# A change to a kernel

A Trainium2 kernel in Tile. Each change is traced through the code before it is run; then its result is given, and at the end why.

## The reference

~~~python
import numpy as np
def setup_inputs():
    batch, m, k, n = 16, 512, 1024, 768
    return {
        "x": np.random.randn(batch, m, k).astype(np.float32),
        "weight": np.random.randn(k, n).astype(np.float32),
        "gamma": np.ones(n, dtype=np.float32),
        "beta": np.zeros(n, dtype=np.float32),
        "eps": np.float32(1e-5),
    }
def reference(x: np.ndarray, weight: np.ndarray, gamma: np.ndarray,
              beta: np.ndarray, eps: float) -> np.ndarray:
    y = np.matmul(x, weight)
    mean = np.mean(y, axis=(0, 1), keepdims=True)
    var = np.var(y, axis=(0, 1), keepdims=True)
    y_norm = (y - mean) / np.sqrt(var + eps)
    return (gamma * y_norm + beta).astype(np.float32)
import numpy as _np_drawn
_drawn = setup_inputs
def setup_inputs():
    _np_drawn.random.seed(243028848)
    return _drawn()
~~~

## The kernel

This version passes the check below.

~~~python
from contextlib import ExitStack
import concourse.bass as bass
import concourse.tile as tile
from concourse import bass_utils, mybir
from concourse.masks import make_identity
from concourse._compat import with_exitstack
@with_exitstack
def kernel_body(
    ctx: ExitStack,
    tc: tile.TileContext,
    x: bass.AP,
    weight: bass.AP,
    gamma: bass.AP,
    beta: bass.AP,
    eps: float,
    out: bass.AP,
):
    nc = tc.nc
    f32 = mybir.dt.float32
    bf16 = mybir.dt.bfloat16
    B, M0, K = x.shape
    Kw, N = weight.shape
    assert K == Kw
    M = B * M0
    P = 128
    assert K % P == 0 and N % P == 0
    K_T = K // P
    N_T = N // P
    M_CHUNK = 512
    M_SUB = M_CHUNK // P
    assert M % M_CHUNK == 0
    M_T = M // M_CHUNK
    x_flat = x.flatten_outer_dims()
    out_flat = out.flatten_outer_dims()
    singles = ctx.enter_context(tc.tile_pool(name="singles", bufs=1))
    xpool = ctx.enter_context(tc.tile_pool(name="xpool", bufs=2))
    xbpool = ctx.enter_context(tc.tile_pool(name="xbpool", bufs=2))
    xtpool = ctx.enter_context(tc.tile_pool(name="xtpool", bufs=2))
    ystore = ctx.enter_context(tc.tile_pool(name="ystore", bufs=1))
    onorm = ctx.enter_context(tc.tile_pool(name="onorm", bufs=3))
    opool = ctx.enter_context(tc.tile_pool(name="opool", bufs=3))
    tpsum = ctx.enter_context(tc.tile_pool(name="tpsum", bufs=2, space=bass.MemoryType.PSUM))
    ypsum = ctx.enter_context(tc.tile_pool(name="ypsum", bufs=4, space=bass.MemoryType.PSUM))
    opsumpool = ctx.enter_context(tc.tile_pool(name="opsum", bufs=2, space=bass.MemoryType.PSUM))
    w_tmp = singles.tile([P, K_T, N], f32)
    nc.sync.dma_start(w_tmp, weight.rearrange("(ko ki) n -> ki ko n", ki=P))
    w_sb = singles.tile([P, K_T, N], bf16)
    nc.vector.tensor_copy(w_sb, w_tmp)
    ident = singles.tile([P, P], bf16)
    make_identity(nc, ident)
    yT_sb = ystore.tile([P, N_T, M], bf16)
    stats_sb = singles.tile([P, N_T, M_T, 6], f32)
    for mt in range(M_T):
        m0 = mt * M_CHUNK
        x_sb = xpool.tile([P, M_SUB, K], f32, tag="x")
        nc.sync.dma_start(x_sb, x_flat[m0:m0 + M_CHUNK].rearrange("(ms mi) k -> mi ms k", mi=P))
        x_bf = xbpool.tile([P, M_SUB, K], bf16, tag="xb")
        nc.scalar.copy(x_bf, x_sb)
        xT_sb = xtpool.tile([P, K_T, M_CHUNK], bf16, tag="xt")
        for kt in range(K_T):
            psum_t = tpsum.tile([P, M_SUB, P], bf16, tag="t")
            for ms in range(M_SUB):
                nc.tensor.transpose(
                    psum_t[:, ms, :],
                    x_bf[:, ms, kt * P:(kt + 1) * P],
                    ident,
                )
            nc.scalar.copy(xT_sb[:, kt, :], psum_t)
        for nt in range(N_T):
            py = ypsum.tile([P, M_CHUNK], f32, tag="y")
            for kt in range(K_T):
                nc.tensor.matmul(
                    py,
                    w_sb[:, kt, nt * P:(nt + 1) * P],
                    xT_sb[:, kt, :],
                    start=(kt == 0),
                    stop=(kt == K_T - 1),
                )
            nc.vector.bn_stats(stats_sb[:, nt, mt, :], py)
            nc.vector.tensor_copy(yT_sb[:, nt, m0:m0 + M_CHUNK], py)
    mv_sb = singles.tile([P, N_T, 2], f32)
    for nt in range(N_T):
        nc.vector.bn_aggr(mv_sb[:, nt, :], stats_sb[:, nt, :, :])
    mean = mv_sb[:, :, 0]
    var = mv_sb[:, :, 1]
    gamma_sb = singles.tile([P, N_T], f32)
    beta_sb = singles.tile([P, N_T], f32)
    for nt in range(N_T):
        nc.sync.dma_start(gamma_sb[:, nt:nt + 1], gamma[nt * P:(nt + 1) * P, None])
        nc.sync.dma_start(beta_sb[:, nt:nt + 1], beta[nt * P:(nt + 1) * P, None])
    scale_sb = singles.tile([P, N_T], f32)
    shift_sb = singles.tile([P, N_T], f32)
    tmp = singles.tile([P, N_T], f32)
    eps_sb = singles.tile([P, 1], f32)
    nc.vector.memset(eps_sb, float(eps))
    nc.scalar.activation(tmp, var, mybir.ActivationFunctionType.Sqrt, bias=eps_sb, scale=1.0)
    nc.vector.reciprocal(scale_sb, tmp)
    nc.vector.tensor_mul(scale_sb, scale_sb, gamma_sb)
    nc.vector.tensor_mul(tmp, mean, scale_sb)
    nc.vector.tensor_sub(shift_sb, beta_sb, tmp)
    for mt in range(M_T):
        m0 = mt * M_CHUNK
        for nt in range(N_T):
            yn = onorm.tile([P, M_CHUNK], bf16, tag="yn")
            nc.scalar.activation(
                yn, yT_sb[:, nt, m0:m0 + M_CHUNK],
                mybir.ActivationFunctionType.Identity,
                bias=shift_sb[:, nt:nt + 1],
                scale=scale_sb[:, nt:nt + 1],
            )
            opsum = opsumpool.tile([P, M_SUB, P], bf16, tag="op")
            for ms in range(M_SUB):
                nc.tensor.transpose(opsum[:, ms, :], yn[:, ms * P:(ms + 1) * P], ident)
            o_sb = opool.tile([P, M_SUB, P], f32, tag="o")
            nc.vector.tensor_copy(o_sb, opsum)
            nc.sync.dma_start(
                out_flat[m0:m0 + M_CHUNK, nt * P:(nt + 1) * P].rearrange("(ms mi) n -> mi ms n", mi=P),
                o_sb,
            )
_INS = ['x', 'weight', 'gamma', 'beta', 'eps']
_OUTS = [((16, 512, 768), 'float32')]
_NUMBERS = {'eps': 9.999999747378752e-06}
def kernel(**inputs):
    import numpy as _np
    import concourse.bacc as _bacc
    import concourse.tile as _tile
    from concourse import mybir as _mybir
    from concourse.bass_utils import run_bass_kernel_spmd as _run
    nc = _bacc.Bacc("TRN2", target_bir_lowering=False, num_devices=1)
    arrays, args = {}, []
    for name in _INS:
        if name in _NUMBERS:
            args.append(_NUMBERS[name])
            continue
        a = _np.ascontiguousarray(inputs[name])
        if a.dtype.kind in "iu":
            a = a.astype(_np.int64)
        arrays[f"in_{name}_dram"] = a
        args.append(nc.dram_tensor(f"in_{name}_dram", a.shape, _mybir.dt.from_np(a.dtype), kind="ExternalInput").ap())
    for i, (shape, dtype) in enumerate(_OUTS):
        dt = _mybir.dt.from_np(_np.dtype(dtype))
        args.append(nc.dram_tensor(f"out_{i}_dram", shape, dt, kind="ExternalOutput").ap())
    with _tile.TileContext(nc) as tc:
        kernel_body(tc, *args)
    r = _run(nc, [arrays], core_ids=[0])
    got = tuple(r.results[0][f"out_{i}_dram"] for i in range(len(_OUTS)))
    return got[0]
~~~

## The check

Each version is built for the chip and then run in the instruction-level simulator with its race detector on. The run must end, and the outputs must be finite and agree with the reference within bounds. A version can fail by a data race, a semaphore race, a deadlock, NaN or inf, wrong values, a read of memory that it has not written, or a refusal by the build. The simulator fills memory that was never written with NaN and refuses most reads of bytes that still belong to an earlier tile. Tile gives a tile its slot at its first write; tiles of one tag take their slots in the order in which the code first writes them, while other ready work may be reordered; a deadlock over slots is found when the kernel is built.

## Change 1, to the kernel above

~~~diff
--- before.py
+++ after.py
@@ -18,105 +18,213 @@
     nc = tc.nc
     f32 = mybir.dt.float32
     bf16 = mybir.dt.bfloat16
+    AF = mybir.ActivationFunctionType
+    ALU = mybir.AluOpType
     B, M0, K = x.shape
     Kw, N = weight.shape
     assert K == Kw
     M = B * M0
     P = 128
-    assert K % P == 0 and N % P == 0
-    K_T = K // P
-    N_T = N // P
-    M_CHUNK = 512
-    M_SUB = M_CHUNK // P
-    assert M % M_CHUNK == 0
-    M_T = M // M_CHUNK
+    NT = N // P
+    KQ = K // 4
+    KT = K // P
+    CH = 512
+    C = M // CH
+    QR = 256
+    QT = QR // 32
+    QU = QT // 2
+    UP = 2
+    QPC = CH // QR
+    EARLY = 5
+    GA = 3
     x_flat = x.flatten_outer_dims()
     out_flat = out.flatten_outer_dims()
     singles = ctx.enter_context(tc.tile_pool(name="singles", bufs=1))
-    xpool = ctx.enter_context(tc.tile_pool(name="xpool", bufs=2))
+    stage = ctx.enter_context(tc.tile_pool(name="stage", bufs=3))
     xbpool = ctx.enter_context(tc.tile_pool(name="xbpool", bufs=2))
-    xtpool = ctx.enter_context(tc.tile_pool(name="xtpool", bufs=2))
-    ystore = ctx.enter_context(tc.tile_pool(name="ystore", bufs=1))
-    onorm = ctx.enter_context(tc.tile_pool(name="onorm", bufs=3))
-    opool = ctx.enter_context(tc.tile_pool(name="opool", bufs=3))
-    tpsum = ctx.enter_context(tc.tile_pool(name="tpsum", bufs=2, space=bass.MemoryType.PSUM))
-    ypsum = ctx.enter_context(tc.tile_pool(name="ypsum", bufs=4, space=bass.MemoryType.PSUM))
-    opsumpool = ctx.enter_context(tc.tile_pool(name="opsum", bufs=2, space=bass.MemoryType.PSUM))
-    w_tmp = singles.tile([P, K_T, N], f32)
-    nc.sync.dma_start(w_tmp, weight.rearrange("(ko ki) n -> ki ko n", ki=P))
-    w_sb = singles.tile([P, K_T, N], bf16)
-    nc.vector.tensor_copy(w_sb, w_tmp)
+    xtpool = ctx.enter_context(tc.tile_pool(name="xtpool", bufs=C - EARLY))
+    ypool = ctx.enter_context(tc.tile_pool(name="ypool", bufs=(GA * C + (NT - GA) * EARLY) + 6))
+    ypsum = ctx.enter_context(tc.tile_pool(name="ypsum", bufs=5, space=bass.MemoryType.PSUM))
+    opsum = ctx.enter_context(tc.tile_pool(name="opsum", bufs=3, space=bass.MemoryType.PSUM))
+    last = {}
+    def seq(bi):
+        ins = bi.ins
+        prev = last.get(ins.engine)
+        if prev is not None:
+            tc.add_manual_dep(
+                ins, prev,
+                mybir.DependencyInfo(mybir.DependencyClass.NoSync, mybir.DependencyReason.DATA),
+                reason="order",
+            )
+        last[ins.engine] = ins.name
+        return bi
     ident = singles.tile([P, P], bf16)
     make_identity(nc, ident)
-    yT_sb = ystore.tile([P, N_T, M], bf16)
-    stats_sb = singles.tile([P, N_T, M_T, 6], f32)
-    for mt in range(M_T):
-        m0 = mt * M_CHUNK
-        x_sb = xpool.tile([P, M_SUB, K], f32, tag="x")
-        nc.sync.dma_start(x_sb, x_flat[m0:m0 + M_CHUNK].rearrange("(ms mi) k -> mi ms k", mi=P))
-        x_bf = xbpool.tile([P, M_SUB, K], bf16, tag="xb")
-        nc.scalar.copy(x_bf, x_sb)
-        xT_sb = xtpool.tile([P, K_T, M_CHUNK], bf16, tag="xt")
-        for kt in range(K_T):
-            psum_t = tpsum.tile([P, M_SUB, P], bf16, tag="t")
-            for ms in range(M_SUB):
-                nc.tensor.transpose(
-                    psum_t[:, ms, :],
-                    x_bf[:, ms, kt * P:(kt + 1) * P],
-                    ident,
-                )
-            nc.scalar.copy(xT_sb[:, kt, :], psum_t)
-        for nt in range(N_T):
-            py = ypsum.tile([P, M_CHUNK], f32, tag="y")
-            for kt in range(K_T):
-                nc.tensor.matmul(
-                    py,
-                    w_sb[:, kt, nt * P:(nt + 1) * P],
-                    xT_sb[:, kt, :],
-                    start=(kt == 0),
-                    stop=(kt == K_T - 1),
-                )
-            nc.vector.bn_stats(stats_sb[:, nt, mt, :], py)
-            nc.vector.tensor_copy(yT_sb[:, nt, m0:m0 + M_CHUNK], py)
-    mv_sb = singles.tile([P, N_T, 2], f32)
-    for nt in range(N_T):
-        nc.vector.bn_aggr(mv_sb[:, nt, :], stats_sb[:, nt, :, :])
-    mean = mv_sb[:, :, 0]
-    var = mv_sb[:, :, 1]
-    gamma_sb = singles.tile([P, N_T], f32)
-    beta_sb = singles.tile([P, N_T], f32)
-    for nt in range(N_T):
-        nc.sync.dma_start(gamma_sb[:, nt:nt + 1], gamma[nt * P:(nt + 1) * P, None])
-        nc.sync.dma_start(beta_sb[:, nt:nt + 1], beta[nt * P:(nt + 1) * P, None])
-    scale_sb = singles.tile([P, N_T], f32)
-    shift_sb = singles.tile([P, N_T], f32)
-    tmp = singles.tile([P, N_T], f32)
     eps_sb = singles.tile([P, 1], f32)
-    nc.vector.memset(eps_sb, float(eps))
-    nc.scalar.activation(tmp, var, mybir.ActivationFunctionType.Sqrt, bias=eps_sb, scale=1.0)
-    nc.vector.reciprocal(scale_sb, tmp)
-    nc.vector.tensor_mul(scale_sb, scale_sb, gamma_sb)
-    nc.vector.tensor_mul(tmp, mean, scale_sb)
-    nc.vector.tensor_sub(shift_sb, beta_sb, tmp)
-    for mt in range(M_T):
-        m0 = mt * M_CHUNK
-        for nt in range(N_T):
-            yn = onorm.tile([P, M_CHUNK], bf16, tag="yn")
-            nc.scalar.activation(
-                yn, yT_sb[:, nt, m0:m0 + M_CHUNK],
-                mybir.ActivationFunctionType.Identity,
-                bias=shift_sb[:, nt:nt + 1],
-                scale=scale_sb[:, nt:nt + 1],
-            )
-            opsum = opsumpool.tile([P, M_SUB, P], bf16, tag="op")
-            for ms in range(M_SUB):
-                nc.tensor.transpose(opsum[:, ms, :], yn[:, ms * P:(ms + 1) * P], ident)
-            o_sb = opool.tile([P, M_SUB, P], f32, tag="o")
-            nc.vector.tensor_copy(o_sb, opsum)
-            nc.sync.dma_start(
-                out_flat[m0:m0 + M_CHUNK, nt * P:(nt + 1) * P].rearrange("(ms mi) n -> mi ms n", mi=P),
-                o_sb,
-            )
+    nc.gpsimd.memset(eps_sb, float(eps))
+    w_sb = singles.tile([P, KT, N], bf16)
+    stats = singles.tile([P, NT, C, 6], f32)
+    mv = singles.tile([P, NT, 2], f32)
+    gamma_sb = singles.tile([P, NT], f32)
+    beta_sb = singles.tile([P, NT], f32)
+    std = singles.tile([P, NT], f32)
+    scale = singles.tile([P, NT], f32)
+    tmp = singles.tile([P, NT], f32)
+    shift = singles.tile([P, NT], f32)
+    warm = singles.tile([P, 1], f32)
+    for nt in range(NT):
+        nc.gpsimd.dma_start(gamma_sb[:, nt:nt + 1], gamma[nt * P:(nt + 1) * P, None])
+        nc.gpsimd.dma_start(beta_sb[:, nt:nt + 1], beta[nt * P:(nt + 1) * P, None])
+    seq(nc.scalar.activation(warm, eps_sb, AF.Sqrt))
+    xs, xb, xT, py, y, ops, ost, wst = {}, {}, {}, {}, {}, {}, {}, {}
+    def load_w(part):
+        n0 = part * P
+        w_st = stage.tile([P, KT, P], f32, tag="st")
+        wst[part] = w_st
+        for i in range(4):
+            eng = nc.sync if i < 2 else nc.scalar
+            seq(eng.dma_start(
+                w_st[32 * i:32 * i + 32],
+                weight[KQ * i:KQ * (i + 1), n0:n0 + P].rearrange("(jj c) n -> c jj n", c=32),
+            ))
+    def cast_w(part):
+        n0 = part * P
+        seq(nc.vector.tensor_copy(w_sb[:, :, n0:n0 + P], wst.pop(part)))
+    def load_x(q):
+        x_st = stage.tile([P, QT, KQ], f32, tag="st")
+        xs[q] = x_st
+        rows = x_flat[q * QR:(q + 1) * QR].rearrange("(t r) k -> r t k", r=32)
+        for i in range(4):
+            eng = nc.sync if i < 2 else nc.scalar
+            seq(eng.dma_start(x_st[32 * i:32 * i + 32], rows[:, :, KQ * i:KQ * (i + 1)]))
+    def cast_x(q, part):
+        x_bf = xbpool.tile([P, UP, KQ, 2], bf16, tag="xb")
+        xb[q, part] = x_bf
+        seq(nc.scalar.copy(
+            x_bf.rearrange("p u k h -> p h u k"),
+            xs[q].rearrange("p (h u) k -> p h u k", h=2)[:, :, part * UP:(part + 1) * UP, :],
+        ))
+    def turn_x(q, part):
+        c, half = divmod(q, QPC)
+        if half == 0 and part == 0:
+            xT_sb = xtpool.tile([P, KT, CH], bf16, tag="xT")
+            xT[c] = xT_sb
+        src = xb.pop((q, part)).rearrange("p u k h -> p (u k h)").bitcast(f32)
+        src = src.rearrange("p (u jj c) -> p u jj c", u=UP, c=32)
+        dst = xT[c].rearrange("p jj m -> p (jj m)").bitcast(f32)
+        dst = dst.rearrange("p (jj q u r) -> p q u jj r", jj=KT, q=QPC, r=32)
+        seq(nc.vector.transpose(dst[:, half, part * UP:(part + 1) * UP], src))
+    def mm(nt, c):
+        y_ps = ypsum.tile([P, CH], f32, tag="y")
+        py[nt, c] = y_ps
+        for jj in range(KT):
+            seq(nc.tensor.matmul(
+                y_ps, w_sb[:, jj, nt * P:(nt + 1) * P], xT[c][:, jj, :],
+                start=(jj == 0), stop=(jj == KT - 1),
+            ))
+    def bn(nt, c):
+        seq(nc.vector.bn_stats(stats[:, nt, c, :], py[nt, c]))
+    def keep(nt, c):
+        y_sb = ypool.tile([P, CH], bf16, tag="y")
+        y[nt, c] = y_sb
+        seq(nc.scalar.copy(y_sb, py.pop((nt, c))))
+    def finish(nts):
+        a, b = nts[0], nts[-1] + 1
+        for nt in nts:
+            seq(nc.vector.bn_aggr(mv[:, nt, :], stats[:, nt, :, :]))
+        seq(nc.scalar.activation(std[:, a:b], mv[:, a:b, 1], AF.Sqrt, bias=eps_sb, scale=1.0))
+        seq(nc.vector.reciprocal(scale[:, a:b], std[:, a:b]))
+        seq(nc.vector.tensor_mul(scale[:, a:b], scale[:, a:b], gamma_sb[:, a:b]))
+        seq(nc.vector.tensor_mul(tmp[:, a:b], mv[:, a:b, 0], scale[:, a:b]))
+        seq(nc.vector.tensor_sub(shift[:, a:b], beta_sb[:, a:b], tmp[:, a:b]))
+    def norm(nt, c):
+        seq(nc.vector.tensor_scalar(
+            y[nt, c], y[nt, c], scale[:, nt:nt + 1], shift[:, nt:nt + 1],
+            op0=ALU.mult, op1=ALU.add,
+        ))
+    def turn_y(key, nts, m0, tiles):
+        o_ps = opsum.tile([P, tiles, len(nts), P], bf16, tag="o")
+        ops[key] = o_ps
+        for s in range(tiles):
+            c, i = divmod(m0 // P + s, CH // P)
+            half, h = divmod(i, 2)
+            for a, nt in enumerate(nts):
+                cols = y[nt, c][:, half * QR:(half + 1) * QR].rearrange("p (m h) -> p h m", h=2)[:, h]
+                seq(nc.tensor.transpose(o_ps[:, s, a, :], cols, ident))
+    def out_copy(key, part, parts, eng):
+        src = ops.pop((key, part))
+        if part == 0:
+            o_sb = stage.tile([P, parts] + list(src.shape[1:]), f32, tag="st")
+            ost[key] = o_sb
+        if eng == "act":
+            seq(nc.scalar.copy(ost[key][:, part], src))
+        else:
+            seq(nc.vector.tensor_copy(ost[key][:, part], src))
+    def store(key, nts, m0, tiles):
+        n0, n1 = nts[0] * P, (nts[-1] + 1) * P
+        seq(nc.sync.dma_start(
+            out_flat[m0:m0 + tiles * P, n0:n1].rearrange("(s p) n -> p s n", p=P),
+            ost.pop(key).rearrange("p q s a n -> p (q s) (a n)"),
+        ))
+    events = []
+    def at(t, fn, *args):
+        events.append((t, len(events), fn, args))
+    W_US, Q_US, MM_US = 1.0, 2.7, 1.75
+    t = 0.0
+    arrive = {}
+    order = [("w", 0), ("w", 1), ("w", 2), ("x", 0), ("x", 1), ("w", 3), ("w", 4), ("w", 5)]
+    order += [("x", q) for q in range(2, C * QPC)]
+    for kind, n in order:
+        if kind == "w":
+            at(t, load_w, n)
+            t += W_US
+            at(t + 2.2, cast_w, n)
+        else:
+            at(t - 3.0, load_x, n)
+            t += Q_US
+            for part in range(QU // UP):
+                at(t + 2.5 + 1.1 * part, cast_x, n, part)
+                at(t + 3.7 + 1.1 * part, turn_x, n, part)
+            arrive[n] = t + 6.0
+    pe = 0.0
+    def unit(nt, c, span):
+        nonlocal pe
+        pe = max(pe, arrive[c * QPC + QPC - 1])
+        at(pe, mm, nt, c)
+        at(pe + 1.9, bn, nt, c)
+        at(pe + 2.7, keep, nt, c)
+        pe += span
+    count = [0]
+    def outputs(nts, t0, step, tiles, parts):
+        rows = tiles * parts * P
+        for b in range(M // rows):
+            m0 = b * rows
+            tb = t0 + step * b
+            for c in range(m0 // CH, (m0 + rows) // CH):
+                for nt in nts:
+                    at(tb - 1.2, norm, nt, c)
+            key = (nts[0], b)
+            for part in range(parts):
+                ti = tb + step / parts * part
+                at(ti, turn_y, (key, part), nts, m0 + part * tiles * P, tiles)
+                eng = "act" if count[0] % 2 == 0 else "dve"
+                count[0] += 1
+                at(ti + 0.9, out_copy, key, part, parts, eng)
+            at(tb + step + 1.2, store, key, nts, m0, tiles * parts)
+    for c in range(C):
+        for nt in range(NT if c < EARLY else GA):
+            unit(nt, c, MM_US)
+    ga = list(range(GA))
+    at(pe + 1.9, finish, ga)
+    outputs(ga, pe + 6.0, 2.24, 2, 2)
+    for nt in range(GA, NT):
+        for c in range(EARLY, C):
+            unit(nt, c, MM_US + (1.3 if nt == GA else 0.45))
+        at(pe + 1.9, finish, [nt])
+        outputs([nt], pe + 7.0, 3.1 if nt < NT - 1 else 1.0, 8, 1)
+    events.sort(key=lambda e: e[:2])
+    for _, _, fn, args in events:
+        fn(*args)
 _INS = ['x', 'weight', 'gamma', 'beta', 'eps']
 _OUTS = [((16, 512, 768), 'float32')]
 _NUMBERS = {'eps': 9.999999747378752e-06}
~~~

### Trace

**Step 1. Hunks in order.**
- Constants: NT=6, KQ=256, KT=8, CH=512, C=16, QR=256, QT=8, QU=4, UP=2, QPC=2, EARLY=5, GA=3.
- Pools: `stage` bufs=3, `xbpool` 2, `xtpool` 11, `ypool` 69, PSUM `ypsum` 5 and `opsum` 3. `xpool`, `ystore`, `onorm`, `opool` and `tpsum` go.
- `seq`: a NoSync edge from each instruction to the previous one on its engine.
- Singles: `w_sb`, `stats`, `mv`, gamma and beta columns, `warm`.
- `load_w`, `load_x`: four DMAs each, two on `nc.sync` and two on `nc.scalar`, into tag "st".
- `cast_x`/`turn_x`: bf16 pairs, turned as f32 32×32 blocks on VectorE.
- `mm`, `bn`, `keep`, `finish`, `norm`, `turn_y`, `out_copy`, `store`: the rest of the work. `o_sb` also takes tag "st".
- `events`: everything is emitted in order of an estimated time.

**Step 2. Space.** Per partition, `xtpool` takes 11·8192 = 90112 bytes and `ypool` 69·1024 = 70656. The largest "st" tile is `x_st`, 8·256·4 = 8192, so `stage` takes 24576. `xbpool` takes 4096, `w_sb` 12288, `stats` 2304 and `ident` 256, with a few hundred bytes of small tiles. The sum is about 204650 bytes. The Trainium skill's SBUF page gives about 208 KiB (212992) usable, so it fits. PSUM: a y tile is 2048 bytes, an o tile 2·3·128·2 = 1536 or 8·128·2 = 2048. 5+3 is 8 banks, which fits exactly.

**Step 3. Does the contraction index agree?** `load_w` puts `weight[256i + 32jj + c]` at partition 32i+c, column block jj. `load_x` puts row 32t+r, column 256i+k at partition 32i+r. After the block turn, partition 32i+c of block jj holds column 256i+32jj+c. Both operands of the matmul carry the same K index.

**Step 4. Does the row order come back?** `cast_x` splits t as (h u) with u=4 and puts h innermost. `dst` places the pair at f32 index q·128 + 32u + r, so bf16 column 256q + 2s + h holds row 256q + 128h + s, with s = 32u+r. `turn_y` takes `"p (m h) -> p h m"` at h, with `half, h = divmod(i, 2)`, which yields row 128i + s. For i=0, 2 and 3 that gives rows 0, 256 and 384 plus s. The store view `"(s p) n -> p s n"` matches. Normal random values give an ordinary exponent in the high half, so the f32 view holds no NaN pattern. The printed lines do not show which access patterns the builder's vector transpose accepts.

**Step 5. Are the statistics complete before use?** The last unit emits `bn` at pe+1.9, then pe grows by at least 1.75, and `finish` comes at the new pe+1.9. `keep` falls at the new pe+0.95, and `norm` at pe+4.8 for the first group. All 16 chunks of each nt are therefore emitted before `bn_aggr`. Column permutation inside a chunk does not alter mean or variance.

**Step 6. The event times at the start.** By hand: `load_w(0)` 0, `load_x(0)` 3.0−3.0 = 0, `load_w(1)` 1, `load_w(2)` 2, `load_x(1)` 5.7−3.0 = 2.7. Casts: `cast_w` 0, 1, 2 at 3.2, 4.2, 5.2. `cast_x(0,0)` is at 5.7+2.5 = 8.2 and `cast_x(0,1)` at 9.3. `load_w(3)` is at 8.4. `load_x(2)` has t = 8.4+3 = 11.4, less 3.0, so about 8.4 also. `turn_x(0,0)` is at 9.4, `turn_x(0,1)` at 10.5, `cast_w(3)` at 9.4+2.2 = 11.6, and `cast_x(1,0)` at 10.9.

**Step 7. Is the early excess over three slots harmful?** w0, x0 and w1 fill the three "st" slots. `load_w(2)` needs a fourth before `cast_w(0)` is emitted. However, `cast_w(0)` is on VectorE, first in that engine's seq chain, and needs only w0's DMAs. It can run while SP and ACT wait, so w2 takes w0's slot. `load_x(1)` likewise waits for `cast_w(1)`, again on VectorE with nothing behind ACT. Emission ahead of a release is not by itself a cycle, so this stretch closes.

**Step 8. The same question at time 8.4.** The live tiles are x0, w2 and x1. w2 is freed by `cast_w(2)` on VectorE, which gives one slot. Two tiles now ask: w3 and x2. If `load_w(3)` comes first, it takes the slot, and x2 must wait for x0, x1 or w3.
- x0's last reader is `cast_x(0,1)`, issued as `seq(nc.scalar.copy(...))`, at 9.3.
- `load_x(2)` uses `eng = nc.sync if i < 2 else nc.scalar` under `seq`, so two of its DMAs stand in ACT's chain at 8.4, ahead of that copy.
- x1's readers `cast_x(1,0)` and `cast_x(1,1)` are later still on ACT.
- w3's reader `cast_w(3)` is on VectorE at 11.6, behind `turn_x(0,1)` at 10.5, which reads `xb[0,1]`, written by `cast_x(0,1)` on ACT.

Every possible release thus depends on an ACT instruction ordered after the two DMAs that need the slot.

**Step 9. Could rounding of 8.4 save it?** If x2 sorts first, it takes w2's slot and w3 waits. The holders are x0, x1 and x2, all read only by ACT casts. `load_w(3)` also has two DMAs on `nc.scalar` at 8.4, ahead of `cast_x(0,1)` at 9.3. The cycle remains in either order, and 9.3 against 8.4 is far beyond rounding.

**Step 10. Could the scheduler lift `cast_x(0,1)` over the DMAs?** `last[ins.engine] = ins.name` with `add_manual_dep(ins, prev, ...)` chains every ACT instruction, DMA issues included, so this work is not free to be reordered. The sync half of the load cannot help either, because it needs the same slot.

**Step 11. Remaining places, briefly.** `norm` works in place over identical bytes with f32 [P,1] scalars from SBUF. `keep` and `out_copy` read PSUM on ACT or VectorE, and GpSimd never touches PSUM. `eps_sb` is written by `nc.gpsimd.memset` before `warm` reads it. The 2-byte transposes write unit-step runs of 128, which the PSUM page of the Trainium skill allows.

**Step 12. Weighing.** Data layout, statistics order and space hold. The fault is the three-slot "st" tag: four tiles (x0, x1, w3, x2) are needed before `cast_x(0,1)`, and the ACT chain forbids that cast from going first. It does not depend on schedule and should be found when the kernel is built. The forecast is a deadlock over slots.

Verdict before the run: it deadlocks (chance of passing: 4 in 100).

### Result

The version deadlocked.

~~~text
DeadlockException: Deadlock detected!
Tile x_st_141 (needed by I-142, InstDMACopy from kernel.py::99) is waiting for a slot of tag 'st' of pool 'stage' (bufs=3); all of that tag's slots are held by w_st_136, x_st_111, x_st_126.
If the tiles on a line above must be live at the same time, raise bufs= for their tag or give some of them another tag.
  line 251, in kernel: with _tile.TileContext(nc) as tc:
~~~

## Trying a fix

Step 8 found this fault. `w_st_136` is w3, `x_st_111` x0 and `x_st_126` x1; `x_st_141` is x2, waiting with all three `stage` slots held. The loaders' two `nc.scalar` DMAs must leave ACT's ordered chain, so that the releasing casts can run; `nc.sync` already issues the other half.

~~~diff
--- before.py
+++ after.py
@@ -83,6 +83,5 @@
         wst[part] = w_st
         for i in range(4):
-            eng = nc.sync if i < 2 else nc.scalar
-            seq(eng.dma_start(
+            seq(nc.sync.dma_start(
                 w_st[32 * i:32 * i + 32],
                 weight[KQ * i:KQ * (i + 1), n0:n0 + P].rearrange("(jj c) n -> c jj n", c=32),
@@ -96,6 +95,5 @@
         rows = x_flat[q * QR:(q + 1) * QR].rearrange("(t r) k -> r t k", r=32)
         for i in range(4):
-            eng = nc.sync if i < 2 else nc.scalar
-            seq(eng.dma_start(x_st[32 * i:32 * i + 32], rows[:, :, KQ * i:KQ * (i + 1)]))
+            seq(nc.sync.dma_start(x_st[32 * i:32 * i + 32], rows[:, :, KQ * i:KQ * (i + 1)]))
     def cast_x(q, part):
         x_bf = xbpool.tile([P, UP, KQ, 2], bf16, tag="xb")
~~~

SP then carries only loads and stores. A waiting load needs casts of earlier tiles, and nothing ahead of those casts on ACT or VectorE needs the waiting load. The store of each `o_sb` is emitted before a third later output tile is first written, so three slots suffice there too. Space and PSUM counts stay unchanged. The remaining risk is a fault in the block transposes or views that the deadlock hid, since nothing has yet been simulated. Chance of passing: 88 in 100.

The patched version passed the check.

The run confirms that both loaders on `nc.sync` end the deadlock and that no fault lay behind it in the simulator; the patched version was not run on a chip. The patch cures the fault and gives up ACT's share in issuing the input loads. The "must leave" of the cause is too strong: `at(t - 3.0, load_x, n)` and `at(t, load_w, n)` set the emission times, and later loads are another place to mend. Neither hunk was tested alone.

## Why change 1 failed

A load that waits for a slot may not stand, in an engine's fixed order, ahead of the instruction that frees it, nor ahead of anything which that instruction needs. The slot wait comes from `bufs=3`, and the fixed order from `seq`. The earlier kernel had no `seq`; its input loads used `nc.sync`, and its `x` tiles had a pool of their own.

On a chip. The build stops while the instructions are being ordered, so no program exists and nothing reaches a chip.

The trace in hindsight. The cause was reached. Step 8 decided it, and step 10 closed the escape by reordering. Both hold. Of the two orders weighed in steps 8 and 9, the message shows the first, with a `w_st` tile holding and an `x_st` tile waiting. Step 4 left the vector transpose's accepted patterns open. The patched version leaves those lines alone and passed, which settles them for the build and the simulator.

To carry over. When manual edges fix each engine's order, list the tag's live tiles at each load or other first write of a tile. Check that neither the instruction that frees the needed slot, on whichever engine it runs, nor anything which that instruction needs is ordered after the write that waits for the slot.
